# A change to a kernel

A Trainium2 kernel in Tile. Each change is traced through the code before it is run; then its result is given, and at the end why.

## The inputs

From the reference program:

~~~python
D_MODEL = 2048
BATCH = 1
SEQ = 512
DEPTH = 1
ATTN_HEAD_DIM = 64
D_ATTN = D_MODEL // 2
N_ATTN_HEADS = D_ATTN // ATTN_HEAD_DIM
ROT_DIM = ATTN_HEAD_DIM // 4
ROPE_THETA = 500000.0
DILATED_PATTERNS = ((128, 1), (512, 4), (2048, 16))
ATTN_BLOCK = 128
SSM_HEAD_DIM = 64
D_SSM = D_MODEL // 2
N_SSM_HEADS = D_SSM // SSM_HEAD_DIM
SSM_GROUPS = 4
SSM_STATE = 128
CONV_WIDTH = 4
SSD_CHUNK = 128
D_CONV = D_SSM + 2 * SSM_GROUPS * SSM_STATE
DT_MIN = 1e-3
DT_MAX = 1e-1
D_MIX = D_ATTN + D_SSM
D_IN = 3 * D_ATTN + D_SSM + D_CONV + N_SSM_HEADS
N_MEM = 256
N_CROSS_HEADS = 4
CROSS_HEAD_DIM = 128
D_CROSS = N_CROSS_HEADS * CROSS_HEAD_DIM
D_FF = 4 * D_MODEL
EPS = 1e-6
kernel_name = "hymba_ssd_dilated_attn_memxattn_sqrelu"
_drawn_inputs = setup_inputs
def setup_inputs(seed: int = 0) -> dict:
    key = jax.random.key(seed)
    ks = jax.random.split(key, 26)
    f32 = jnp.float32
    def nrm(k, shape, scale):
        return jax.random.normal(k, shape, f32) * scale
    def gain(k, shape):
        return 1.0 + 0.02 * jax.random.normal(k, shape, f32)
    dt0 = jnp.exp(jax.random.uniform(ks[9], (DEPTH, N_SSM_HEADS), f32, math.log(DT_MIN), math.log(DT_MAX)))
    return {
        "x": nrm(ks[0], (BATCH, SEQ, D_MODEL), 1.0),
        "mem": nrm(ks[1], (BATCH, N_MEM, D_MODEL), 1.0),
        "positions": jnp.broadcast_to(jnp.arange(SEQ, dtype=jnp.int32), (BATCH, SEQ)),
        "g_mix": gain(ks[2], (DEPTH, D_MODEL)),
        "w_in": nrm(ks[3], (DEPTH, D_MODEL, D_IN), D_MODEL ** -0.5),
        "g_q": gain(ks[4], (DEPTH, ATTN_HEAD_DIM)),
        "g_k": gain(ks[5], (DEPTH, ATTN_HEAD_DIM)),
        "g_attn_out": gain(ks[6], (DEPTH, D_ATTN)),
        "conv_w": nrm(ks[7], (DEPTH, CONV_WIDTH, D_CONV), CONV_WIDTH ** -0.5),
        "conv_b": nrm(ks[8], (DEPTH, D_CONV), 0.02),
        "dt_bias": dt0 + jnp.log(-jnp.expm1(-dt0)),
        "a_log": jnp.log(jax.random.uniform(ks[10], (DEPTH, N_SSM_HEADS), f32, 1.0, 16.0)),
        "d_skip": 1.0 + 0.1 * jax.random.normal(ks[11], (DEPTH, N_SSM_HEADS), f32),
        "g_ssm_out": gain(ks[12], (DEPTH, D_SSM)),
        "w_out": nrm(ks[13], (DEPTH, D_MIX, D_MODEL), D_MIX ** -0.5),
        "g_cross": gain(ks[14], (DEPTH, D_MODEL)),
        "g_mem": gain(ks[15], (DEPTH, D_MODEL)),
        "w_cq": nrm(ks[16], (DEPTH, D_MODEL, D_CROSS), D_MODEL ** -0.5),
        "w_ckv": nrm(ks[17], (DEPTH, D_MODEL, 2 * D_CROSS), D_MODEL ** -0.5),
        "g_cq": gain(ks[18], (DEPTH, CROSS_HEAD_DIM)),
        "g_ck": gain(ks[19], (DEPTH, CROSS_HEAD_DIM)),
        "w_co": nrm(ks[20], (DEPTH, D_CROSS, D_MODEL), D_CROSS ** -0.5),
        "g_mlp": gain(ks[21], (DEPTH, D_MODEL)),
        "w_up": nrm(ks[22], (DEPTH, D_MODEL, D_FF), D_MODEL ** -0.5),
        "w_down": nrm(ks[23], (DEPTH, D_FF, D_MODEL), D_FF ** -0.5),
    }
def setup_inputs(seed=0):
    import zlib
    import numpy as np
    out = dict(_drawn_inputs(seed))
    spreads = {}
    factors = {'g_q': 5.86,
     'g_k': 5.041,
     'g_attn_out': 5.111,
     'conv_b': 3.896,
     'g_ssm_out': 5.409,
     'g_cross': 8.0,
     'g_mem': 8.0,
     'g_cq': 8.0,
     'g_ck': 8.0,
     'g_mlp': 10.027}
    for name, (base, spread) in spreads.items():
        noise = np.random.default_rng([zlib.crc32(name.encode()), seed]).standard_normal(out[name].shape)
        drawn = base * np.exp(spread * noise) if base else spread * noise
        out[name] = jnp.asarray(drawn.astype(out[name].dtype))
    for name, factor in factors.items():
        out[name] = (out[name] * factor).astype(out[name].dtype)
    return out
~~~

## The kernel

This version passes the check below. Parts that the changes do not touch are left out, as marked.

~~~python
from contextlib import ExitStack
import numpy as np
import concourse.bass as bass
import concourse.tile as tile
from concourse import mybir
from concourse._compat import with_exitstack
F32 = mybir.dt.float32
F32R = mybir.dt.float32r
I32 = mybir.dt.int32
AF = mybir.ActivationFunctionType
OP = mybir.AluOpType
AX = mybir.AxisListType
S = 512
D = 2048
NT = 4
NK = 16
# ... lines 17 to 22 stand in the diff
C_COL, C_ID, C_TRI, C_FREQ, C_SEL, C_ROW, C_MASK = 0, 192, 320, 448, 456, 472, 640
C_COLS = 1152
COL_VECTORS = (("g_mix", 16), ("g_cross", 16), ("g_mem", 16), ("g_mlp", 16), ("g_attn_out", 8), ("g_ssm_out", 8),
               ("g_cq", 1), ("g_ck", 1), ("conv_b", 16))
def pack_vectors(inputs):
# ... lines 28 to 30 left out
    for name, n in COL_VECTORS:
        c[:, o:o + n] = inputs[name][0].reshape(n, 128).T
        o += n
    for w in range(4):
        c[:, o:o + 16] = inputs["conv_w"][0, w].reshape(16, 128).T
        o += 16
    c[:, o:o + 8] = np.repeat(inputs["d_skip"][0].reshape(8, 2).T, 64, axis=0)
# ... lines 38 to 52 left out
def pack_rows(w, n):
    k, m = w.shape
    return np.ascontiguousarray(w.reshape(k // 256, 2, 128, m // n, n).transpose(3, 0, 2, 1, 4))
# ... lines 56 to 58 left out
def pack_up(w):
    k, m = w.shape
    t = w.reshape(k // 512, 2, 2, 128, m // 256, 2, 128).transpose(4, 0, 3, 5, 2, 1, 6)
    return np.ascontiguousarray(np.stack([t[:, :, :, 1, 0], t[:, :, :, 0, 0], t[:, :, :, 0, 1], t[:, :, :, 1, 1]], axis=3))
def pack(inputs):
    w = inputs["w_in"][0]
    v = np.concatenate([w[:, 2048:3072], w[:, 6144:6160]], axis=1)
    return {
        "vec": pack_vectors(inputs),
        "x": np.ascontiguousarray(inputs["x"][0]),
        "xT": np.ascontiguousarray(inputs["x"][0].T),
        "memT": np.ascontiguousarray(inputs["mem"][0].T.reshape(8, 2, 128, 256).transpose(0, 2, 1, 3)),
        "pos": np.ascontiguousarray(inputs["positions"][0].reshape(4, 128).T),
        "wqk": pack_rows(w[:, :2048], 512),
        "wv0": pack_rows(v[:, :320], 320),
        "wv1": pack_rows(v[:, 320:640], 320),
        "wv2": pack_rows(v[:, 640:], 400),
        "wzx": pack_cols(w[:, 3072:6144]),
        "wout": pack_rows(inputs["w_out"][0], 512),
        "wcq": pack_rows(inputs["w_cq"][0], 512),
# ... lines 79 to 89 stand in the diff
    cp = ctx.enter_context(tc.tile_pool(name="cp", bufs=1))
    wp = ctx.enter_context(tc.tile_pool(name="wp", bufs=2))
    dp = ctx.enter_context(tc.tile_pool(name="dp", bufs=1, space=bass.MemoryType.DRAM))
    sp = ctx.enter_context(tc.tile_pool(name="sp", bufs=4))
    pp = ctx.enter_context(tc.tile_pool(name="pp", bufs=8, space=bass.MemoryType.PSUM))
    bp = ctx.enter_context(tc.tile_pool(name="bp", bufs=NBUF))
    mixer = ExitStack()
# ... lines 97 to 104 stand in the diff
        return pp.tile([128, 512], F32, name=tag, tag=tag, bufs=MMB if tag == "mm" else 8 - MMB)
    def h3(ap, a):
        return ap.rearrange("p (a b) -> p a b", a=a)
    act.preload_act_table_set("natural_log_exp_and_others")
    cst = cp.tile([128, C_COLS], F32, name="cst")
    nc.sync.dma_start(cst[:, :C_ID], vec[:, :C_ID])
    ident = cst[:, C_ID:C_ID + 128]
    nmask = cst[:, C_MASK:C_MASK + 512]
    tri = cst[:, C_TRI:C_TRI + 128]
    ones = cp.tile([128, 128], F32, name="ones")
    nc.gpsimd.memset(ones, 1.0)
    for _ in range(WARM):
        pe.matmul(bank()[:, :128], ones, ones, start=True, stop=True)
# ... lines 118 to 124 left out
    c_attn, c_ssm, c_ck, c_cb, dsk = (cols[n] for n in ("g_attn_out", "g_ssm_out", "g_ck", "conv_b", "d_skip"))
    c_cw = [cols[f"w{i}"] for i in range(4)]
    gq_b, gk_b = cst[:, C_ROW:C_ROW + 64], cst[:, C_ROW + 64:C_ROW + 128]
# ... lines 128 to 136 left out
        dve.scalar_tensor_tensor(dst, t, 1.5, y, op0=OP.add, op1=OP.mult)
    def rsqrt_bank(ps, n):
        v, y, t = big(), big(), big()
        dve.tensor_scalar(v, ps, 1.0 / n, EPS, op0=OP.mult, op1=OP.add)
        act.activation(y, v, AF.Ln)
        act.activation(y, y, AF.Exp, scale=-0.5)
        act.activation(t, y, AF.Square)
        dve.scalar_tensor_tensor(t, t, -0.5, v, op0=OP.mult, op1=OP.mult)
        dve.scalar_tensor_tensor(y, t, 1.5, y, op0=OP.add, op1=OP.mult)
        return y
    def split(src, w=512):
        hi, lo = big(F32R), big(F32R)
        act.activation(hi[:, :w], src, AF.Copy)
        dve.tensor_tensor(lo[:, :w], src, hi[:, :w].bitcast(F32), OP.subtract)
        return hi, lo
    def split_scaled(ps, col, w=512):
        hi, lo = big(F32R), big(F32R)
        act.activation(hi[:, :w], ps, AF.Copy, scale=col)
        dve.scalar_tensor_tensor(lo[:, :w], ps, col, hi[:, :w].bitcast(F32), op0=OP.mult, op1=OP.subtract)
        return hi, lo
    def load(src):
        a, n = src.shape[1], src.shape[2]
        raw = wp.tile([128, 1024], F32, name="wr", tag="wr", bufs=WR)[:, :a * n]
        nc.sync.dma_start(h3(raw, a), src)
        return raw, a, a * n
    def weights(src):
        with tc.high_priority(PRI):
            raw, a, n = src if isinstance(src, tuple) else load(src)
            hi = wp.tile([128, 1024], F32R, name="wh", tag="wh", bufs=WH)[:, :n]
            lo = wp.tile([128, 1024], F32R, name="wl", tag="wl", bufs=WH)[:, :n]
            act.activation(hi, raw, AF.Copy)
            dve.tensor_tensor(lo, raw, hi.bitcast(F32), OP.subtract)
        return h3(hi, a), h3(lo, a)
    def mm3(ps, l, r, start, stop):
# ... lines 171 to 179 stand in the diff
            ahd = ahead[k // 2] if k // 2 < len(ahead) else w[k // 2]
# ... lines 181 to 191 stand in the diff
        nk = len(acts)
        for k in range(0, nk, 8):
            wh, wl = weights(w[k // 8])
            for kk in range(8):
                mm3(ps, (wh[:, kk, :], wl[:, kk, :]), acts[k + kk], k + kk == 0, k + kk == nk - 1)
        return ps
    def transposes(dst, srcs):
        for i, src in enumerate(srcs):
            pe.transpose(dst[:, i * 128:i * 128 + src.shape[0]], src, ident)
    def token_sums(sq, nt):
        p, s = bank(), small(nt, "ts")
        for t in range(nt):
            pe.matmul(p[:, t:t + 1], sq[:, t * 128:t * 128 + 128], onec, start=True, stop=True)
        dve.tensor_copy(s, p[:, :nt])
        return s
    xt_raw, ahead, ahead_1 = [], [], []
    pos_i = cp.tile([128, 4], I32, name="pos_i")
    first = wp.tile([128, 1024], F32, name="wr", tag="wr", bufs=WR)
    ahead.append((first, 2, 1024))
    for d in range(NK):
        xt_raw.append(big())
# ... lines 213 to 219 stand in the diff
            nc.sync.dma_start(cst[:, C_ID:], vec[:, C_ID:])
    hT = []
    rx = cp.tile([128, 4], F32, name="rx")
    rx2 = cp.tile([128, 4], F32, name="rx2")
    rb = cp.tile([128, 512], F32, name="rb")
    def split_h(i):
        if i == 0:
            hi = wp.tile([128, 1024], F32R, name="wh", tag="wh", bufs=WH)
            lo = wp.tile([128, 1024], F32R, name="wl", tag="wl", bufs=WH)
            ahead[0] = h3(hi, 2), h3(lo, 2)
        for d in range(2 * i, 2 * i + 2):
            hT.append(split_scaled(xt_raw[d], c_mix[:, d:d + 1]))
            if i == 0:
                w = slice(d * 512, d * 512 + 512)
                act.activation(hi[:, w], first[:, w], AF.Copy)
                dve.tensor_tensor(lo[:, w], first[:, w], hi[:, w].bitcast(F32), OP.subtract)
    sel = cp.tile([32, 16], F32R, name="sel")
    def first_chunk(i):
        for d in range(2 * i, 2 * i + 2):
            act.activation(xt_raw[d], xt_raw[d], AF.Square)
# ... lines 240 to 262 left out
    def ts(out_, in_, a, b=None, op0=OP.mult, op1=OP.add):
# ... lines 264 to 274 left out
    for e in (24, 17, 10):
# ... lines 276 to 279 left out
        r_ += [ts(jk, ang, 2.0 ** -e, MAGIC), ts(jk, jk, MAGIC, op0=OP.subtract), stt(ang, jk, -(2.0 ** e), ang),
               ts(red, jk, m_hi) if e == 24 else stt(red, jk, m_hi, red), stt(red, jk, m_lo, red)]
    r_ += [tt(ang, ang, red, OP.add), ts(jk, ang, 1.0 / TWO_PI, MAGIC), ts(jk, jk, MAGIC, op0=OP.subtract)]
    p1 = 6.28125
    p2 = float(np.round((TWO_PI - p1) * 2.0 ** 21) / 2.0 ** 21)
    p3 = float(TWO_PI - p1 - p2)
    r_ += [stt(ang, jk, -pc, ang) for pc in (p1, p2, p3)]
    r_ += [ts(ang, ang, 0.25), tt(zz, ang, ang), ts(sn, zz, 1.0 / 362880.0)]
    r_ += [stt(sn, sn, cf, zz, OP.add, OP.mult) for cf in (-1.0 / 5040.0, 1.0 / 120.0, -1.0 / 6.0)]
    r_ += [stt(sn, sn, 1.0, ang, OP.add, OP.mult), ts(cs, zz, -1.0 / 3628800.0)]
    r_ += [stt(cs, cs, cf, zz, OP.add, OP.mult) for cf in (1.0 / 40320.0, -1.0 / 720.0, 1.0 / 24.0, -0.5)]
    r_ += [ts(cs, cs, 1.0, op0=OP.add)]
    for _ in range(2):
        r_ += [tt(zz, sn, sn), stt(sn, sn, 2.0, cs, OP.mult, OP.mult), ts(cs, zz, -2.0, 1.0)]
    r_ += [cpy(rope_c[:, :, i, :], h3(cs, 4)) for i in range(2)]
# ... lines 295 to 301 stand in the diff
            with tc.manual_schedule():
                ps = gemm_rows(hT, wqk[0], ahead=ahead, hooks=(split_h, first_chunk))
            token_norm()
        sq = small(32, "sqh")
        qn = []
        for t in range(NT):
            q, b = big(), big()
            qn.append(q)
            act.activation(q, ps[t], AF.Copy)
            act.activation(b, q, AF.Square)
            dve.tensor_reduce(sq[:, t * 8:t * 8 + 8], h3(b, 8), AX.X, OP.add)
        rs = small(32, "rs")
        rxb = rx[:, :, None].to_broadcast([128, 4, 8])
        dve.tensor_tensor(h3(sq, 4), h3(sq, 4), rx2[:, :, None].to_broadcast([128, 4, 8]), OP.mult)
        rsqrt(rs, sq, 64)
        dve.tensor_tensor(h3(rs, 4), h3(rs, 4), rxb, OP.mult)
        for t in range(NT):
            q3 = h3(qn[t], 8)
            dve.tensor_tensor(q3, q3, rs[:, t * 8:t * 8 + 8, None].to_broadcast([128, 8, 64]), OP.mult)
            dve.tensor_tensor(q3, q3, g_b[:, None, :].to_broadcast([128, 8, 64]), OP.mult)
            q4 = q3[:, :, 0:16].rearrange("p h (a b) -> p h a b", a=2)
            ta, tb = small(128, "ta"), small(128, "tb")
            ta4 = ta.rearrange("p (h a b) -> p h a b", h=8, a=2)
            tb4 = tb.rearrange("p (h a b) -> p h a b", h=8, a=2)
            dve.tensor_tensor(ta4, q4, rope_c[:, t, None, :, :].to_broadcast([128, 8, 2, 8]), OP.mult)
            for i in range(2):
# ... lines 328 to 333 stand in the diff
            o = big()
# ... lines 335 to 348 stand in the diff
            if h0 == 10:
                dve.scalar_tensor_tensor(dtr[:, t, :], ps[t][:, 384:400], rx[:, t:t + 1], dtb, op0=OP.mult, op1=OP.add)
            for h in range(nh):
                V[t, h0 + h] = b[:, h * 64:h * 64 + 64]
    dt = cp.tile([128, 4, 16], F32, name="dt")
    dtf, dtrf = dt.rearrange("p a b -> p (a b)"), dtr.rearrange("p a b -> p (a b)")
    u, s1, z1, p1t = small(64, "u"), small(64, "s1"), small(64, "z1"), small(64, "p1")
    act.activation(u, dtrf, AF.Abs)
    act.activation(u, u, AF.Exp, scale=-1.0)
    dve.tensor_scalar(z1, u, 2.0, None, op0=OP.add)
# ... lines 359 to 362 left out
    for kk in (17, 15, 13, 11, 9, 7, 5, 3):
        dve.scalar_tensor_tensor(p1t, p1t, 1.0 / kk, z1, op0=OP.add, op1=OP.mult)
    dve.scalar_tensor_tensor(p1t, p1t, 1.0, s1, op0=OP.add, op1=OP.mult)
# ... lines 366 to 374 left out
    p = bank()
# ... lines 376 to 378 left out
    dve.tensor_tensor(ddtf, p[:, 64:128], acsf, OP.subtract)
# ... lines 380 to 385 left out
    act.activation(a2r, acs, AF.Copy)
    dve.tensor_copy(a2[:, :, 0:16], a2r.bitcast(F32))
    dve.tensor_tensor(a2[:, :, 16:32], acs, a2r.bitcast(F32), OP.subtract)
    p = bank()
    for t in range(NT):
        pe.transpose(p[0:32, t * 128:t * 128 + 128], a2[:, t, :], ident)
# ... lines 392 to 398 stand in the diff
            P = []
# ... lines 400 to 406 stand in the diff
                                         nmx[:, t:t + 1])
                act.activation(b[:, :n], b[:, :n], AF.Exp, scale=-1.0, bias=nmx[:, t:t + 1],
                               accum_out=den[:, t:t + 1])
            rd = small(4, "rd")
            dve.reciprocal(rd, den)
            for t in range(NT):
                n = (t + 1) * 128
                dve.tensor_scalar(P[t][:, :n], P[t][:, :n], rd[:, t:t + 1], None, op0=OP.mult)
            for grp in ((0,), (1, 3), (2,)):
                p, o = bank(), 0
                b = big()
                for kb in grp:
                    PT[a, kb] = b[:, o:o + 512 - kb * 128]
                    for t in range(kb, NT):
                        pe.transpose(p[:, o:o + 128], P[t][:, kb * 128:kb * 128 + 128], ident)
# ... lines 422 to 440 left out
    def conv(ps, ci):
        b, r_ = big(), big()
        dve.tensor_tensor(r_, ps, rb, OP.mult)
        act.activation(b, r_, AF.Identity, bias=c_cb[:, ci:ci + 1], scale=c_cw[3][:, ci:ci + 1])
        for s in range(1, 4):
            dve.scalar_tensor_tensor(b[:, s:], r_[:, :512 - s], c_cw[3 - s][:, ci:ci + 1], b[:, s:],
                                     op0=OP.mult, op1=OP.add)
# ... lines 448 to 451 left out
    for j in range(8):
        attention(j)
        g = j // 2
        if j % 2 == 0:
# ... lines 456 to 461 stand in the diff
        BS[g] = big()
        act.activation(BS[g][:, :384], p[:, :384], AF.Copy)
        p = bank()
        for c in range(4):
            cs_ = slice(c * 128, c * 128 + 128)
# ... lines 467 to 473 stand in the diff
            act.activation(q, b, AF.Square)
            if acc is None:
                acc = q
            else:
# ... lines 478 to 488 stand in the diff
        dve.tensor_tensor(zt, zp, rb, OP.mult)
        e = silu_gate(zt)
        dve.tensor_tensor(zt, zt, e, OP.mult)
        p = bank()
        transposes(p, [xt[:, c * 128:c * 128 + 128] for c in range(4)])
        xd, xdd = scratch(), scratch()
# ... lines 495 to 499 left out
        st = bank()
        for c in range(3):
            cs_ = slice(c * 128, c * 128 + 128)
            pe.matmul(st[:, cs_], BS[g][:, cs_], xdd[:, cs_], start=True, stop=True)
        H = scratch()
# ... lines 505 to 530 left out
        for c in range(4):
# ... lines 532 to 535 left out
            for a in range(2):
                o = c * 128 + a * 64
                if c:
                    pe.matmul(y[64 * a:64 * a + 64, cs_], H[:, o - 128:o - 64], Ce[a][:, cs_], start=False, stop=True)
        dve.scalar_tensor_tensor(xt, xt, dsk[:, j:j + 1], y, op0=OP.mult, op1=OP.add)
        dve.tensor_tensor(xt, xt, zt, OP.mult)
        return xt
    Y = []
    prev = None
    for j in range(9):
        if j < 8:
            xt = conv(gemm_cols(hT, wzx[8 + j]), j)
            zp = gemm_cols(hT, wzx[j])
        if prev:
# ... lines 550 to 557 stand in the diff
    ss2 = cp.tile([128, 16], F32, name="ss2")
    ss3 = cp.tile([128, 16], F32, name="ss3")
    x2d = dp.tile([4, 4, 128, 512], F32, name="x2d")
    x3d = dp.tile([4, 4, 128, 512], F32, name="x3d")
    def residual(b, ps, t, n, ss_, dst):
        q = big()
# ... lines 564 to 570 stand in the diff
        for t in range(NT):
            xr.append(big())
            nc.sync.dma_start(xr[t], x[t * 128:t * 128 + 128, n * 512:n * 512 + 512])
        ps = gemm_rows(cat, wout[n])
        for t in range(NT):
            residual(xr[t], ps[t], t, n, ss2, x2d)
        for i in range(4):
# ... lines 578 to 583 stand in the diff
        rsqrt(r, s4, D)
        dve.tensor_scalar(v, s4, 1.0 / D, EPS, op0=OP.mult, op1=OP.add)
        return r, v
    def split_to(hi, lo, src):
        act.activation(hi, src, AF.Copy)
        dve.tensor_tensor(lo, src, hi.bitcast(F32), OP.subtract)
    H0, H1 = slice(0, 256), slice(256, 512)
    order = [wcq[0, 0]]
    for k in range(8):
        order += [wcq[0, k + 1] if k < 7 else wckv[0, 0], wco[k // 2, k % 2]]
    order += [wckv[0, k] for k in range(1, 8)] + [wckv[1, k] for k in range(8)]
    raws, wts, cow = [], [], []
    def fetch():
        if len(raws) < len(order):
            raws.append(load(order[len(raws)]))
    def take():
        p = len(wts) + len(cow) // 2
        if p == len(order):
            return
        if p % 2 or p > 16 or p == 0:
            wts.append(weights(raws[p]))
        else:
            cow.extend(split(raws[p][0][:, i * 512:i * 512 + 512]) for i in range(2))
# ... lines 607 to 617 stand in the diff
    r2, v2 = row_rstd(ss2)
    memT, msq = [], []
    def mem_unit(k):
        b = big()
        nc.gpsimd.dma_start(h3(b, 2), memT_d[k])
        mh, ml = big(F32R), big(F32R)
        for i, m in enumerate((H0, H1)):
            g = c_mem[:, 2 * k + i:2 * k + i + 1]
            act.activation(mh[:, m], b[:, m], AF.Copy, scale=g)
            dve.scalar_tensor_tensor(ml[:, m], b[:, m], g, mh[:, m].bitcast(F32), op0=OP.mult, op1=OP.subtract)
            memT.append((mh[:, m], ml[:, m]))
        act.activation(b, b, AF.Square)
        if k:
            dve.tensor_tensor(msq[0], msq[0], b, OP.add)
        else:
            msq.append(b)
# ... lines 634 to 663 left out
    P, qcT, kcT = {}, [], []
# ... lines 665 to 671 left out
        dve.tensor_reduce(nm, h3(s, 2), AX.X, OP.max, negate=True)
# ... lines 673 to 684 left out
    def probs_T(h):
        pt = []
        for m in range(2):
# ... lines 688 to 690 left out
            if m:
                act.activation(b, p, AF.Copy)
            else:
                dve.tensor_copy(b, p)
            pt.append(b)
        return pt
    def weighted(h, pt, vc):
        p = bank("mm")
        for m in range(2):
            pe.matmul(p, vc[m][:, h * 128:h * 128 + 128], pt[m], start=m == 0, stop=m == 1)
        return split(p)
    XF = []
    def forms_T(n, xr):
        for j in range(4):
            p = bank("aux" if n % 2 else "mm")
            transposes(p, [xr[t][:, j * 128:j * 128 + 128] for t in range(NT)])
# ... lines 707 to 718 stand in the diff
            hl_ = split(src)
            out_ += [tuple(a[:, H] for a in hl_) for H in (H0, H1)]
        XF.append(out_)
    def load_rows(n):
        xr = []
        for t in range(NT):
            xr.append(big())
            nc.gpsimd.dma_start(xr[t], x2d[t, n])
        return xr
    def third_out(n, xr, ps):
        xs = []
        for t in range(NT):
            dve.tensor_tensor(xr[t], xr[t], ps[t], OP.add)
# ... lines 732 to 737 stand in the diff
        for t in range(NT):
# ... lines 739 to 750 stand in the diff
        shi = wq.tile([128, 1024], F32R, name="sh", tag="sh")
        act.activation(hi[:, :768], raw[:, 256:], AF.Copy)
        s1, s2, s3, s4 = (sw[:, 256 * i:256 * i + 256] for i in range(4))
        dve.tensor_tensor(s1, w21, w22, OP.add)
        dve.tensor_tensor(s2, s1, w11, OP.subtract)
        dve.tensor_tensor(s3, w11, w21, OP.subtract)
        dve.tensor_tensor(s4, w12, s2, OP.subtract)
        act.activation(shi, sw, AF.Copy)
        lo = wp.tile([128, 1024], F32R, name="wl", tag="wl", bufs=WH)
        slo = wq.tile([128, 1024], F32R, name="sl", tag="sl")
        dve.tensor_tensor(lo[:, :768], raw[:, 256:], hi[:, :768].bitcast(F32), OP.subtract)
        dve.tensor_tensor(slo, sw, shi.bitcast(F32), OP.subtract)
        wf = [tuple(h3(a[:, 256 * i:256 * i + 256], 2) for a in (hi, lo)) for i in range(3)]
# ... lines 764 to 788 stand in the diff
    c2 = cp.tile([128, 4], F32, name="c2")
    uw, uf = [], []
    with tc.manual_schedule():
        ps = [bank("mm") for _ in range(NT)]
        for k in range(8):
# ... lines 794 to 797 left out
        psk = [bank() for _ in range(2)]
        for k in range(8):
            take()
            if k == 0:
                dve.tensor_tensor(msq[0][:, H0], msq[0][:, H0], msq[0][:, H1], OP.add)
# ... lines 803 to 816 left out
        for k in range(8):
# ... lines 818 to 821 left out
            if k == 1:
                head_scale(kc, head_rstd(sq), range(2))
                xr = [load_rows(0)]
# ... lines 825 to 846 left out
        for n in range(4):
# ... lines 848 to 853 left out
            if n:
                xc = list(forms_T(n - 1, xs))
                hl = big(F32R), big(F32R)
# ... lines 857 to 871 left out
        for d in range(2):
            up_products(pu, 0, d, uf[0])
        uf.append(up_forms(uw[2]))
        xc = list(forms_T(3, xs))
        hl = big(F32R), big(F32R)
        forms(xc[0], xc[1], hl, H0)
        third_sums(3, xr[3])
        for d in range(2):
            up_products(pu, 1, d, uf[1])
        uf.append(up_forms(uw[3]))
        forms(xc[2], xc[3], hl, H1)
        for q in (2, 3):
            for d in range(2):
                up_products(pu, q, d, uf[q])
    up_out(0, pu)
# ... lines 887 to 931 stand in the diff
    nc = _bacc.Bacc("TRN2", target_bir_lowering=False, num_devices=1)
    arrays, args = {}, []
    packed = pack({k: np.asarray(v) for k, v in inputs.items()})
    for name in _ARRAYS:
        a = packed[name]
        arrays[f"in_{name}_dram"] = a
        args.append(nc.dram_tensor(f"in_{name}_dram", a.shape, mybir.dt.from_np(a.dtype), kind="ExternalInput").ap())
    args.append(nc.dram_tensor("out_0_dram", (1, S, D), F32, kind="ExternalOutput").ap())
    with tile.TileContext(nc) as tc:
        tile_layer(tc, *args)
    r = _run(nc, [arrays], core_ids=[0])
    return r.results[0]["out_0_dram"]
~~~

## The check

Each version is built for the chip and then run in the instruction-level simulator with its race detector on. The run must end, and the outputs must be finite and agree with the reference within bounds. A version can fail by a data race, a semaphore race, a deadlock, NaN or inf, wrong values, a read of memory that it has not written, or a refusal by the build. The simulator fills memory that was never written with NaN and refuses most reads of bytes that still belong to an earlier tile. Tile gives a tile its slot at its first write; tiles of one tag take their slots in the order in which the code first writes them, while other ready work may be reordered; a deadlock over slots is found when the kernel is built. The race detector takes semaphore waits and drains, with what follows from them, as order. Queue order serves between TensorE's matmuls and transposes, except in the row-tile case below; on another engine it does not order a compute instruction's write after an earlier compute instruction's read, whatever the distance. It also counts as data races, when nothing orders them, two engines on one PSUM bank and 32-partition quadrant, reads included; two matmuls from different row tiles of one tiling mode into one bank and quadrant; and two Pool instructions in which different Q7 cores both read or both write the same 16 partitions, the cores being counted from each operand's start partition. A wait on an engine's compute instruction covers its earlier compute instructions. Most reads of SBUF or PSUM bytes last written under another tensor's name are refused, padding included.

## Change 1, to the kernel above

~~~diff
--- before.py
+++ after.py
@@ -17,6 +17,7 @@
 NH = 16
 FF = 8192
 FCH = 1024
+DS = 1024
 EPS = 1e-6
 MAGIC = 12582912.0
 TWO_PI = 2.0 * np.pi
@@ -79,11 +80,12 @@
         "wckv": pack_rows(inputs["w_ckv"][0], 512),
         "wco": pack_rows(inputs["w_co"][0], 512),
         "wup": pack_up(inputs["w_up"][0]),
-        "wdown": pack_rows(inputs["w_down"][0], 512),
+        "wds": pack_up(inputs["w_down"][0][:, :DS]),
+        "wdp": pack_rows(inputs["w_down"][0][:, DS:], 512),
     }
 @with_exitstack
-def tile_layer(ctx, tc, vec, x, xT, memT_d, pos, wqk, wv0, wv1, wv2, wzx, wout, wcq, wckv, wco, wup, wdown,
-               out):
+def tile_layer(ctx, tc, vec, x, xT, memT_d, pos, wqk, wv0, wv1, wv2, wzx, wout, wcq, wckv, wco, wup, wds, wdp,
+               out, dump=None):
     nc = tc.nc
     act, dve, pe = nc.scalar, nc.vector, nc.tensor
     out = out[0]
@@ -97,8 +99,8 @@
     bq = mixer.enter_context(tc.tile_pool(name="bq", bufs=NBUFQ))
     def big(dtype=F32):
         return bp.tile([128, 512], dtype, name="b", tag="b")
-    def scratch():
-        return bq.tile([128, 512], F32, name="q", tag="q")
+    def scratch(dtype=F32):
+        return bq.tile([128, 512], dtype, name="q", tag="q")
     def small(w, name="s"):
         return sp.tile([128, w], F32, name=name, tag=f"s{w}", bufs=4 if w > 32 else 12)
     def bank(tag="aux"):
@@ -171,9 +173,11 @@
         pe.matmul(ps, l[0], r[0], start=start, stop=False)
         pe.matmul(ps, l[0], r[1], start=False, stop=False)
         pe.matmul(ps, l[1], r[0], start=False, stop=stop)
-    def gemm_rows(acts, w, nt=NT, ahead=(), hooks=None):
+    def tile_order(nt, last):
+        return [(kk, t) for t in range(nt) for kk in range(2)] if last else [(kk, t) for kk in range(2) for t in range(nt)]
+    def gemm_rows(acts, w, nt=NT, ahead=(), hooks=None, banks=None):
         n, nk = w.shape[3], 2 * w.shape[0]
-        ps = [bank("mm") for _ in range(nt)]
+        ps = banks or [bank("mm") for _ in range(nt)]
         for k in range(0, nk, 2):
             if hooks:
                 hooks[0](k // 2)
@@ -181,11 +185,10 @@
             wh, wl = ahd if isinstance(ahd, tuple) and len(ahd) == 2 else weights(ahd)
             if hooks:
                 hooks[1](k // 2)
-            for kk in range(2):
-                for t in range(nt):
-                    ts = slice(t * 128, t * 128 + 128)
-                    mm3(ps[t][:, :n], (acts[k + kk][0][:, ts], acts[k + kk][1][:, ts]),
-                        (wh[:, kk, :], wl[:, kk, :]), k + kk == 0, k + kk == nk - 1)
+            for kk, t in tile_order(nt, k == nk - 2):
+                ts = slice(t * 128, t * 128 + 128)
+                mm3(ps[t][:, :n], (acts[k + kk][0][:, ts], acts[k + kk][1][:, ts]),
+                    (wh[:, kk, :], wl[:, kk, :]), k + kk == 0, k + kk == nk - 1)
         return ps
     def gemm_cols(acts, w):
         ps = bank("mm")
@@ -213,7 +216,7 @@
         nc.sync.dma_start(xt_raw[d], xT[d * 128:d * 128 + 128, :])
         if d < 2:
             nc.sync.dma_start(first[:, d * 512:d * 512 + 512], wqk[0, 0, :, d])
-        elif d in (3, 5, 10, 13):
+        elif d in (3, 5):
             ahead.append(load(wqk[0, len(ahead)]))
         if d == 3:
             nc.sync.dma_start(pos_i, pos)
@@ -295,7 +298,7 @@
     r_ += [ts(rope_s[:, :, 0, :], h3(sn, 4), -1.0), cpy(rope_s[:, :, 1, :], h3(sn, 4))]
     n_ = -(-len(r_) // 6)
     rope_steps = [[], *(r_[i * n_:(i + 1) * n_] for i in range(6)), []]
-    def qk_chunk(i, g_b, dst):
+    def qk_chunk(i, g_b):
         if i:
             ps = gemm_rows(hT, wqk[i], ahead=ahead_1 if i == 1 else ())
         else:
@@ -328,6 +331,8 @@
                 dve.tensor_tensor(tb4[:, :, i, :], q4[:, :, 1 - i, :],
                                   rope_s[:, t, None, i, :].to_broadcast([128, 8, 8]), OP.mult)
             dve.tensor_tensor(q4, ta4, tb4, OP.add)
+        return qn
+    def qk_T(qn, dst):
         for j in range(4):
             p = bank()
             transposes(p, [qn[t][:, j * 128:j * 128 + 128] for t in range(NT)])
@@ -335,14 +340,18 @@
             act.activation(o, p, AF.Copy)
             dst.append(o)
     qT, kT = [], []
-    qk_chunk(0, gq_b, qT)
-    qk_chunk(1, gq_b, qT)
-    qk_chunk(2, gk_b, kT)
-    qk_chunk(3, gk_b, kT)
+    qn_ = None
+    for i in range(4):
+        qn = qk_chunk(i, gq_b if i < 2 else gk_b)
+        if i:
+            qk_T(qn_, qT if i < 3 else kT)
+        qn_ = qn
     V = {}
     dtr = cp.tile([128, 4, 16], F32, name="dtr")
     for h0, nh, w in ((0, 5, wv0), (5, 5, wv1), (10, 6, wv2)):
         ps = gemm_rows(hT, w[0])
+        if h0 == 5:
+            qk_T(qn_, kT)
         for t in range(NT):
             b = big()
             act.activation(b[:, :nh * 64], ps[t][:, :nh * 64], AF.Copy, scale=rx[:, t:t + 1])
@@ -392,7 +401,18 @@
     act.activation(acsT, p[0:32, :], AF.Copy)
     O = []
     def attention(j):
-        PT = {}
+        PT, Q, K = {}, [], []
+        kl = scratch(F32R)
+        for a in range(2):
+            hs, os = (slice(64 * b, 64 * b + 64) for b in (a, 1 - a))
+            q_, k_ = scratch(F32R), scratch(F32R)
+            act.activation(q_[hs, :], qT[j][hs, :], AF.Copy)
+            dve.tensor_tensor(q_[os, :], qT[j][hs, :], q_[hs, :].bitcast(F32), OP.subtract)
+            act.activation(k_[hs, :], kT[j][hs, :], AF.Copy)
+            act.activation(k_[os, :], kT[j][hs, :], AF.Copy)
+            dve.tensor_tensor(kl[hs, :], kT[j][hs, :], k_[hs, :].bitcast(F32), OP.subtract)
+            Q.append(q_)
+            K.append(k_)
         for a in range(2):
             hs = slice(64 * a, 64 * a + 64)
             nmx, den = small(4, "nmx"), small(4, "den")
@@ -400,7 +420,9 @@
             for t in range(NT):
                 n = (t + 1) * 128
                 s = bank()
-                pe.matmul(s[:, :n], qT[j][hs, t * 128:t * 128 + 128], kT[j][hs, :n], start=True, stop=True)
+                m, ts = max(n, 256), slice(t * 128, t * 128 + 128)
+                pe.matmul(s[:, :m], Q[a][:, ts], K[a][:, :m], start=True, stop=False)
+                pe.matmul(s[:, :m], Q[a][hs, ts], kl[hs, :m], start=False, stop=True)
                 b = big()
                 P.append(b)
                 dve.tensor_tensor_reduce(b[:, :n], s[:, :n], nmask[:, 512 - n:512], 1.0, 3e38, OP.add, OP.min,
@@ -456,6 +478,7 @@
             BT[g] = conv(gemm_cols(hT, wzx[16 + g]), 8 + g)
         else:
             CT[g] = conv(gemm_cols(hT, wzx[20 + g]), 12 + g)
+    if dump: dump("O", O)
     for g in range(4):
         p = bank()
         transposes(p, [BT[g][:, c * 128:c * 128 + 128] for c in range(3)])
@@ -467,7 +490,7 @@
             pe.matmul(p[:, cs_], BT[g][:, cs_], CT[g][:, cs_], start=True, stop=True)
         CB[g] = big()
         dve.tensor_tensor(h3(CB[g], 4), h3(p, 4), tri[:, None, :].to_broadcast([128, 4, 128]), OP.mult)
-    def norm_cols(tiles, cols_, n):
+    def norm_row(tiles, n):
         acc = None
         for b in tiles:
             q = big()
@@ -478,11 +501,12 @@
                 dve.tensor_tensor(acc, acc, q, OP.add)
         p = bank()
         pe.matmul(p, ones, acc, start=True, stop=True)
-        r = rsqrt_bank(p, n)
+        return rsqrt_bank(p, n)
+    def norm_cols(tiles, cols_, r):
         for i, b in enumerate(tiles):
             dve.scalar_tensor_tensor(b, b, cols_[:, i:i + 1], r, op0=OP.mult, op1=OP.mult)
-    norm_cols(O, c_attn, 1024)
-    cat = [split(b) for b in O]
+    rO = norm_row(O, 1024)
+    cat, catY = [], []
     def ssd(j, xt, zp):
         g = j // 2
         zt = big()
@@ -550,8 +574,12 @@
             Y.append(ssd(j - 1, *prev))
             if j % 2 == 0:
                 g = (j - 1) // 2
-                norm_cols(Y[2 * g:2 * g + 2], c_ssm[:, 2 * g:2 * g + 2], 256)
+                norm_cols(Y[2 * g:2 * g + 2], c_ssm[:, 2 * g:2 * g + 2], norm_row(Y[2 * g:2 * g + 2], 256))
+                catY += [split(b) for b in Y[2 * g:2 * g + 2]]
+            norm_cols(O[j - 1:j], c_attn[:, j - 1:j], rO)
+            cat.append(split(O[j - 1]))
         prev = (xt, zp)
+    if dump: dump("Yn", Y)
     mixer.close()
     wq = ctx.enter_context(tc.tile_pool(name="wq", bufs=WQ, reuse_waits="tile"))
     xres = {}
@@ -564,7 +592,8 @@
         dve.tensor_tensor(b, b, ps, OP.add)
         act.activation(q, b, AF.Square, accum_out=ss_[:, 4 * t + n:4 * t + n + 1])
         act.dma_start(dst[t, n], b)
-    cat += [split(b) for b in Y]
+    if dump: dump("On", O)
+    cat += catY
     x2T = []
     for n in range(4):
         xr = []
@@ -578,6 +607,7 @@
             p = bank()
             transposes(p, [xr[t][:, i * 128:i * 128 + 128] for t in range(NT)])
             x2T.append(split_scaled(p, c_cross[:, 4 * n + i:4 * n + i + 1]))
+        if dump: dump("x2_%d" % n, xr)
     def row_rstd(ss_):
         s4, r, v = small(4, "s4"), cp.tile([128, 4], F32, name="rr", tag="rr", bufs=2), cp.tile([128, 4], F32, name="rv", tag="rv", bufs=2)
         dve.tensor_reduce(s4, h3(ss_, 4), AX.X, OP.add)
@@ -607,11 +637,10 @@
         fetch()
     def mms(ps, acts, i, k, nk):
         wh, wl = wts[i]
-        for kk in range(2):
-            for t in range(len(ps)):
-                ts = slice(t * 128, t * 128 + 128)
-                mm3(ps[t], (acts[2 * k + kk][0][:, ts], acts[2 * k + kk][1][:, ts]), (wh[:, kk, :], wl[:, kk, :]),
-                    k + kk == 0, 2 * k + kk == 2 * nk - 1)
+        for kk, t in tile_order(len(ps), k == nk - 1):
+            ts = slice(t * 128, t * 128 + 128)
+            mm3(ps[t], (acts[2 * k + kk][0][:, ts], acts[2 * k + kk][1][:, ts]), (wh[:, kk, :], wl[:, kk, :]),
+                k + kk == 0, 2 * k + kk == 2 * nk - 1)
     for _ in range(3):
         fetch()
     take()
@@ -707,12 +736,15 @@
             xc = big()
             act.activation(xc, p, AF.Copy, scale=c_mlp[:, 4 * n + j:4 * n + j + 1])
             yield xc
-    def forms(xa, xb, hl, half):
+    def sums(xa, xb):
         f1, f2 = big(), big()
         dve.tensor_tensor(f1[:, H0], xa[:, H1], xa[:, H0], OP.subtract)
         dve.tensor_tensor(f1[:, H1], xb[:, H1], f1[:, H0], OP.subtract)
         dve.tensor_tensor(f2[:, H0], xb[:, H1], xa[:, H1], OP.subtract)
         dve.tensor_tensor(f2[:, H1], xb[:, H0], f1[:, H1], OP.subtract)
+        return f1, f2
+    def forms(xa, xb, hl, half):
+        f1, f2 = sums(xa, xb)
         out_ = [tuple(a[:, half] for a in hl)]
         split_to(*out_[0], xa[:, H0])
         for src in (xb, f1, f2):
@@ -732,6 +764,7 @@
             xs.append(big())
             act.activation(xs[t], xr[t], AF.Copy, scale=r2[:, t:t + 1])
             act.dma_start(x3d[t, n], xr[t])
+        if dump: dump("x3_%d" % n, xr)
         return xs
     def third_sums(n, xr):
         q = big()
@@ -739,12 +772,11 @@
             act.activation(q, xr[t], AF.Square, accum_out=ss3[:, 4 * t + n:4 * t + n + 1])
     prods = ((0, 0, 0, H0), (1, 1, 0, H1), (2, 6, 1, H0), (3, 3, 1, H1), (4, 4, 2, H0), (5, 5, 2, H1), (6, 2, 3, H0))
     adr = [dp.tile([128, 512], F32, name=f"a{f}") for f in range(FF // 128)]
-    def up_weights(f, q):
+    def up_weights(f, q, w=wup):
         raw = wp.tile([128, 1024], F32, name="wr", tag="wr", bufs=WR)
-        nc.sync.dma_start(raw, wup[f, q].rearrange("p a b c -> p (a b c)"))
-        return f, q, raw
-    def up_forms(w):
-        f, q, raw = w
+        nc.sync.dma_start(raw, w[f, q].rearrange("p a b c -> p (a b c)"))
+        return raw
+    def up_forms(raw):
         w21, w11, w12, w22 = (raw[:, 256 * i:256 * i + 256] for i in range(4))
         hi = wp.tile([128, 1024], F32R, name="wh", tag="wh", bufs=WH)
         sw = wq.tile([128, 1024], F32, name="sw", tag="sw")
@@ -764,25 +796,30 @@
         return wf + [tuple(h3(a[:, 256 * i:256 * i + 256], 2) for a in (shi, slo)) for i in range(4)]
     def up_bank(f):
         return [bank("aux" if f % 2 else "mm") for _ in range(4)]
-    def up_products(ps, q, d, wf):
+    def up_products(ps, q, d, wf, forms_=None, nq=4):
         for wi, xi, b, H in prods:
-            w, xf = wf[wi], XF[2 * q + d][xi]
-            st, sp_ = q == 0 and d == 0 and H is H0, q == 3 and d == 1
+            w, xf = wf[wi], (forms_ or XF)[2 * q + d][xi]
+            st, sp_ = q == 0 and d == 0 and H is H0, q == nq - 1 and d == 1
             pe.matmul(ps[b][:, H], w[0][:, d], xf[0], start=st, stop=False, skip_group_check=True)
             pe.matmul(ps[b][:, H], w[0][:, d], xf[1], start=False, stop=False, skip_group_check=True)
             pe.matmul(ps[b][:, H], w[1][:, d], xf[0], start=False, stop=sp_, skip_group_check=True)
-    def up_out(f, ps):
-        p1, p2, p4, p5, p6, p7, p3 = (ps[b][:, H] for _, _, b, H in prods)
-        s, u, oa, ob = big(), big(), big(), big()
-        act.activation(s[:, H0], p1, AF.Copy)
-        dve.tensor_tensor(oa[:, H0], p2, s[:, H0], OP.add)
-        dve.tensor_tensor(u[:, H0], p6, s[:, H0], OP.add)
+    def combine(banks, copy):
+        p1, p2, p4, p5, p6, p7, p3 = (banks[b][:, H] for _, _, b, H in prods)
+        u, oa, ob = big(), big(), big()
+        if copy:
+            s = big()
+            act.activation(s[:, H0], p1, AF.Copy)
+            p1 = s[:, H0]
+        dve.tensor_tensor(oa[:, H0], p2, p1, OP.add)
+        dve.tensor_tensor(u[:, H0], p6, p1, OP.add)
         dve.tensor_tensor(u[:, H1], p7, u[:, H0], OP.add)
-        dve.tensor_tensor(s[:, H1], p5, u[:, H0], OP.add)
+        dve.tensor_tensor(u[:, H0], p5, u[:, H0], OP.add)
         dve.tensor_tensor(ob[:, H1], p5, u[:, H1], OP.add)
         dve.tensor_tensor(ob[:, H0], p4, u[:, H1], OP.add)
-        dve.tensor_tensor(oa[:, H1], p3, s[:, H1], OP.add)
-        for i, o in enumerate((oa, ob)):
+        dve.tensor_tensor(oa[:, H1], p3, u[:, H0], OP.add)
+        return oa, ob
+    def up_out(f, ps):
+        for i, o in enumerate(combine(ps, True)):
             act.activation(o, o, AF.Relu)
             act.activation(o, o, AF.Square)
             act.dma_start(adr[2 * f + i], o)
@@ -887,45 +924,134 @@
     r3, _ = row_rstd(ss3)
     dve.tensor_tensor(c2, r3, r3, OP.mult)
     dve.tensor_tensor(c2, c2, v2, OP.mult)
-    for f in range(1, FF // 256):
+    LAST = FF // 256 - 1
+    for f in range(1, LAST):
         ps = up_bank(f)
         for q in range(4):
             wf = up_forms(up_weights(f, q))
             for d in range(2):
                 up_products(ps, q, d, wf)
         up_out(f, ps)
-    acc = {}
-    for f in range(FF // FCH):
-        aT = []
-        for i in range(FCH // 128):
-            H = slice(i % 2 * 512, i % 2 * 512 + 512)
-            if f or i >= 4:
-                b, hi, lo = big(), big(F32R), big(F32R)
+    NC, NP = FF // FCH, FCH // 256
+    steps = [("U", 0, LAST, q, 4) for q in range(4)]
+    for c in range(NC):
+        for g in ("P0", "S0", "S1", "P1", "S2", "S3") if c < NC - 1 else ("P0", "S0", "S1", "S2", "S3", "P1"):
+            n = 4 if g[0] == "P" else FCH // 512
+            steps += [(g[0], c, int(g[1]), q, n) for q in range(n)]
+    raws, wts, banks, acc, accs = {}, {}, {}, {}, {}
+    araw, aT, AF_ = {}, {}, {}
+    tags = [1]
+    def load_step(i):
+        if i < len(steps):
+            kind, c, j, q, n = steps[i]
+            if kind == "P":
+                raws[i] = load(wdp[j, c * n + q])
             else:
-                if i % 2 == 0:
-                    wide = [wq.tile([128, 1024], dt_, name=n, tag=n) for n, dt_ in (("sw", F32), ("sh", F32R), ("sl", F32R))]
-                b, hi, lo = (w[:, H] for w in wide)
-            nc.sync.dma_start(b, adr[f * FCH // 128 + i])
-            split_to(hi, lo, b)
-            aT.append((hi, lo))
-        for n in range(4):
-            if f == 0:
+                raws[i] = up_weights(j, c * n + q, wup if kind == "U" else wds)
+    def prep_step(i):
+        if i < len(steps):
+            wts[i] = weights(raws.pop(i)) if steps[i][0] == "P" else up_forms(raws.pop(i))
+    def mm_step(i):
+        kind, c, j, q, n = steps[i]
+        if q == 0:
+            tags[0] += 1
+            banks[kind, c, j] = [bank("mm" if tags[0] % 2 else "aux") for _ in range(4)]
+        ps, w = banks[kind, c, j], wts.pop(i)
+        if kind == "P":
+            if c == 0 and q == 0:
                 for t in range(NT):
-                    acc[t, n] = big()
-                    nc.sync.dma_start(acc[t, n], x3d[t, n])
-            ps = gemm_rows(aT, wdown[n, f * FCH // 256:(f + 1) * FCH // 256])
+                    acc[t, j] = big()
+                    nc.sync.dma_start(acc[t, j], x3d[t, j + DS // 512])
+            for kk, t in tile_order(NT, q == n - 1):
+                ts = slice(t * 128, t * 128 + 128)
+                mm3(ps[t], tuple(a[:, ts] for a in aT[c, q][kk]), (w[0][:, kk, :], w[1][:, kk, :]),
+                    q + kk == 0, q == n - 1 and kk == 1)
+        else:
+            for d in range(2):
+                up_products(ps, q, d, w, None if kind == "U" else [AF_[c, k] for k in range(NP)], n)
+    def evac_step(i):
+        kind, c, j, q, n = steps[i]
+        if i < 0 or q < n - 1:
+            return
+        ps = banks.pop((kind, c, j))
+        if kind == "U":
+            up_out(j, ps)
+        elif kind == "P":
             for t in range(NT):
-                dve.scalar_tensor_tensor(acc[t, n], ps[t], c2[:, t:t + 1], acc[t, n], op0=OP.mult, op1=OP.add)
-                if f == FF // FCH - 1:
-                    nc.sync.dma_start(out[t * 128:t * 128 + 128, n * 512:n * 512 + 512], acc[t, n])
+                dve.scalar_tensor_tensor(acc[t, j], ps[t], c2[:, t:t + 1], acc[t, j], op0=OP.mult, op1=OP.add)
+                if c == NC - 1:
+                    o = DS + j * 512
+                    nc.sync.dma_start(out[t * 128:t * 128 + 128, o:o + 512], acc[t, j])
+        else:
+            if c == 0:
+                accs[j] = [big() for _ in range(3)]
+                accs[j].append(big() if j % 2 == 0 else accs[j - 1][3][:, H1])
+            for b in range(4):
+                w = slice(0, 512 if b < 3 else 256)
+                if c:
+                    dve.tensor_tensor(accs[j][b][:, w], ps[b][:, w], accs[j][b][:, w], OP.add)
+                else:
+                    act.activation(accs[j][b][:, w], ps[b][:, w], AF.Copy)
+    def a_load(c, p):
+        araw[c, p] = [big(), big()]
+        for k in range(2):
+            nc.sync.dma_start(araw[c, p][k], adr[c * FCH // 128 + 2 * p + k])
+    def a_split(c, p):
+        aT[c, p] = [split(b) for b in araw[c, p]]
+    def a_forms(c, p):
+        hl = aT[c, p] + [split(f) for f in sums(*araw.pop((c, p)))]
+        fs = [tuple(a[:, H] for a in p_) for p_ in hl for H in (H0, H1)]
+        AF_[c, p] = fs[:1] + fs[2:]
+    o2s = {}
+    def cols_sum(j):
+        o2s[j] = combine(accs[j], False)
+    def cols_out(j):
+        o2 = o2s[j]
+        for tp in range(2):
+            p, r = bank("mm" if tags[0] % 2 == 0 else "aux"), big()
+            for i in range(2):
+                t, h = 2 * tp + i, slice(256 * i, 256 * i + 256)
+                nc.sync.dma_start(r[:, h], x3d[t, j // 2, :, j % 2 * 256:j % 2 * 256 + 256])
+                for k in range(2):
+                    pe.transpose(p[:, 256 * i + 128 * k:256 * i + 128 * k + 128], o2[k][:, t * 128:t * 128 + 128], ident)
+                dve.scalar_tensor_tensor(r[:, h], p[:, h], c2[:, t:t + 1], r[:, h], op0=OP.mult, op1=OP.add)
+                nc.sync.dma_start(out[t * 128:t * 128 + 128, j * 256:j * 256 + 256], r[:, h])
+    tasks = {}
+    for c in range(NC):
+        b = 4 + 16 * c
+        for at, fn, p in ((-8, a_load, 0), (-8, a_load, 1), (-7, a_split, 0), (-7, a_forms, 0), (-6, a_split, 1),
+                          (-6, a_forms, 1), (0, a_load, 2), (0, a_load, 3), (1, a_split, 2), (1, a_forms, 2),
+                          (2, a_split, 3), (2, a_forms, 3)) if c else (
+                         (-3, a_load, 0), (-3, a_load, 1), (-2, a_split, 0), (-1, a_load, 2), (-1, a_split, 1), (-1, a_forms, 0),
+                         (0, a_load, 3), (0, a_split, 2), (1, a_split, 3), (1, a_forms, 1), (2, a_forms, 2), (3, a_forms, 3)):
+            tasks.setdefault(b + at, []).append((fn, c, p))
+    for at, fn, j in ((0, cols_sum, 0), (0, cols_sum, 1), (1, cols_sum, 2), (1, cols_out, 0), (2, cols_out, 1),
+                      (2, cols_sum, 3), (3, cols_out, 2), (3, cols_out, 3)):
+        tasks.setdefault(len(steps) - 4 + at, []).append((fn, j))
+    def run_steps(a, b):
+        for i in range(a, b):
+            load_step(i + 2)
+            prep_step(i + 1)
+            for t in tasks.get(i, ()):
+                t[0](*t[1:])
+            evac_step(i - 1)
+            mm_step(i)
+    load_step(0)
+    load_step(1)
+    prep_step(0)
+    with tc.manual_schedule():
+        run_steps(0, MAN)
+    run_steps(MAN, len(steps))
+    evac_step(len(steps) - 1)
 NBUF = 68
 NBUFQ = 12
 WR, WH, WQ = 3, 2, 2
 MMB = 4
 WARM = 12
+MAN = 0
 PRI = 100
 _ARRAYS = ("vec", "x", "xT", "memT", "pos", "wqk", "wv0", "wv1", "wv2", "wzx", "wout", "wcq", "wckv", "wco",
-           "wup", "wdown")
+           "wup", "wds", "wdp")
 def kernel(**inputs):
     import concourse.bacc as _bacc
     from concourse.bass_utils import run_bass_kernel_spmd as _run
~~~

### Trace

1. Hunks in order.
 - `DS`, `wds`/`wdp`: w_down split at column 1024; new inputs; `dump=None`.
 - `scratch(dtype)`: tag "q" also holds F32R.
 - `tile_order`: the last K pair of `gemm_rows`/`mms` runs t-outer.
 - `ahead`: loads only at d=3, 5.
 - `qk_chunk`/`qk_T`: transposes are delayed by one chunk; `qn` lives longer (tag "b").
 - `attention`: F32R split scores in scratch, width `m`.
 - `norm_row`/`norm_cols`, `cat`/`catY`: splits move into the ssd loop.
 - `sums`, `up_weights`, `up_forms`, `combine`: refactored.
 - Tail: a 132-step pipeline with tags mm/aux, wr/wh/wl, sw/sh/sl and b.

2. `tile_order`. At k == nk-2 the pairs run (0,0),(1,0),(0,1),(1,1)… Each bank still receives kk=0 before kk=1; start needs k+kk==0, stop the final pair. `ts` is a local slice. Closed.

3. `ahead`. It starts with `first`, then `load(wqk[0, 1])` at d=3 and `load(wqk[0, 2])` at d=5, so its length is 3 and WR is 3. From k//2=3 on, `w[k // 2]` is loaded at once. Indices agree.

4. `qk_T`. The loop transposes chunks 0, 1 into qT at i=1, 2, chunk 2 into kT at i=3, and chunk 3 into kT at h0==5, before attention. Both lists reach 8. Large tiles at h0==5: 32 (hT) + 8 (qT) + 4 (kT) + 4 (qn) + 4 (V) = 52 plus temporaries, under 68.

5. Attention bytes. For a=0, hs=0:64 and os=64:128. `q_[hs]` is hi, `q_[os]` is q minus hi; both DVE inputs start at hs and only the output moves. `k_` holds hi in both halves; `kl[hs]` is the low part. The first matmul, K=128, gives qhi·khi + qlo·khi; the second, K=64, adds qhi·klo. At t=0, n=128 and m=256: columns 128..255 are computed from written data and not read, since the DVE takes `s[:, :n]`. All moving columns are written 512 wide. No unwritten read.

6. Do the two matmuls into one bank conflict as row tiles? One uses 128 rows, the other a 64-row tile: different tiling modes, while the check names different row tiles of one mode. The a=0 and a=1 small tiles use separate live `s` tiles; between owners of a bank stands the DVE read. Start is set only on the first, covering the same columns and quadrants; as the Trainium skill's PSUM page states, the second then accumulates where bits are set. Closed.

7. Scratch slots: `kl` and two pairs are 5 per j, with 12 slots. j=2 needs slots from j=0, whose readers are score matmuls earlier in the code. No cycle.

8. ssd loop. At j=1..8 `norm_cols(O[j-1:j], …)` then `split(O[j - 1])`; `catY` grows at j=2,4,6,8 for Y pairs 0..3. Final cat is 8+8 = 16 in the old order, `cat += catY`. `rO` reads every O before any is scaled. Tiles early in j=6: hT 32, cat 10, O 3, catY 8, Y 1, rO 1, two groups of BS/CB/CT 6, xt 1 = 62, then conv 2 and ssd temporaries, about 67. At j=7 the start is 63, but hT's last readers are that iteration's gemms, earlier than ssd(6). Some ssd lines are left out; the printed ones fit.

9. `combine`. u0 is p6+p1, u1 = p7+u0, then u0 becomes p5+u0 after u1 has read it; ob1 = p5+u1, ob0 = p4+u1, oa1 = p3+u0. This equals the old algebra. With copy, each DVE instruction has one PSUM input, as the PSUM page requires; without, all are SBUF.

10. Steps. U is 0..3; c starts at b=4+16c; c=7 starts at 116, its S3 is 126,127 and P1 is 128..131; total 132. Weights: P reads `wdp[j, 4c+q]` (32 chunks of 256 rows), S reads `wds[j, 2c+q]` (16 of 512). `pack_up` rows are 512q+256d+128·half, matching pair 2q+d and blocks `adr[8c+2p+k]`. `fs[:1] + fs[2:]` drops xa's H1, leaving the seven in the order prods uses. With nq=2, stop is at q=1, d=1. Start is on each bank's H0 product, which precedes its H1 product.

11. Task timing. c=0: splits of pairs 0..3 at steps 2,3,4,5 against P uses at 4,5,6,7; forms at 3,5,6,7 against S0 at 8. c≥1: pairs 2 and 3 split at b+1 and b+2, used at b+2 and b+3. `adr` 62, 63 come from `up_out(31)` at step 4, long before their loads.

12. Slots of wp: prep(i+1) precedes mm(i), so two wh/wl (and sh/sl) are live, with 2 slots; their predecessors were read by mm(i-1). wr holds at most three. Closed.

13. Can tag "b" lock? U: XF is 56, but each U step is the last reader of 14, so step 3 has room. Steady c≥1 at offset 10: acc 8 + accs 14 + current pairs 32 + next pair 0's 8 + araw 2 + aT of pair 1's 4 = 68, and `sums` then needs f1. Its slot comes when S3's first step (offset 14) ends pairs 0 and 1. Do offsets 10..14 need a later "b" tile? P and S evacuations for c≥1 write existing acc/accs; preps use wp and wq. So that work proceeds ahead of f1, `run_steps(MAN, …)` being outside manual scheduling. A stall, not a cycle. c=0→1: accs for j=2, 3 come later, and 63 is reached at step 14 before them, so S2 evacuation at 18 fits. Closed.

14. Banks. U takes aux (tag 2) after f=30's mm; groups alternate, each evacuated before the tag returns. P1 of c=7 is tag 50, aux; `cols_out` then takes mm, freed by S3's evacuation at 128. `cols_sum(3)` is at 130, after that. `accs[1][3]` is `accs[0][3][:, H1]`, a 256-wide view, and only its H0 is used.

15. `cols_out`: x3d column block j//2, offset j%2·256, out columns 256j: agrees. P outputs use x3d[j+2] and o=1024+512j. The DVE read of one half and the transpose of the other share a bank, which Tile serialises.

16. `with tc.manual_schedule(): run_steps(0, MAN)` is empty as MAN=0; no printed line shows that an empty block is refused.

17. Weighing: no fault found. The riskiest access is f1's slot in `sums` at a full tag "b", closed by S3's matmuls needing no new "b" tile. The forecast is a pass, with slot pressure as the leading residual risk.

Verdict before the run: it passes the check (chance of passing: 76 in 100).

### Result

The version passed the check.

## Why change 1 passed

A near version deadlocked:

~~~text
DeadlockException: Deadlock detected!
Tile wr_140 (needed by I-141, InstDMACopy from kernel.py::162) is waiting for a slot of tag 'wr' (without tag= or offset=, a tile's tag is its name) of pool 'wp' (bufs=3); all of that tag's slots are held by wr_107, wr_120, wr_128.
If the tiles on a line above must be live at the same time, raise bufs= for their tag or give some of them another tag.
  line 1050, in kernel: with tile.TileContext(nc) as tc:
~~~

From that version to this one (the hunks that bear on the fault; 7 others are left out):

~~~diff
--- before.py
+++ after.py
@@ -212,15 +212,14 @@
     first = wp.tile([128, 1024], F32, name="wr", tag="wr", bufs=WR)
     ahead.append((first, 2, 1024))
-    with tc.manual_schedule():
-        for d in range(NK):
-            xt_raw.append(big())
-            nc.sync.dma_start(xt_raw[d], xT[d * 128:d * 128 + 128, :])
-            if d < 2:
-                nc.sync.dma_start(first[:, d * 512:d * 512 + 512], wqk[0, 0, :, d])
-            elif d in (3, 5, 10, 13):
-                ahead.append(load(wqk[0, len(ahead)]))
-            if d == 3:
-                nc.sync.dma_start(pos_i, pos)
-                nc.sync.dma_start(cst[:, C_ID:], vec[:, C_ID:])
+    for d in range(NK):
+        xt_raw.append(big())
+        nc.sync.dma_start(xt_raw[d], xT[d * 128:d * 128 + 128, :])
+        if d < 2:
+            nc.sync.dma_start(first[:, d * 512:d * 512 + 512], wqk[0, 0, :, d])
+        elif d in (3, 5):
+            ahead.append(load(wqk[0, len(ahead)]))
+        if d == 3:
+            nc.sync.dma_start(pos_i, pos)
+            nc.sync.dma_start(cst[:, C_ID:], vec[:, C_ID:])
     hT = []
     rx = cp.tile([128, 4], F32, name="rx")
~~~

The change could most easily have broken at the prefetch loop. Tag "wr" has `WR` = 3 slots. The passing version writes `first`, then loads `elif d in (3, 5)`: three tiles, all fitting. The next printed "wr" load, `w[3]` in chunk 0, stands inside `tc.manual_schedule()` but after `split_h(0)` has read `first`, so a slot can come free.

The near version wrapped the loop in `with tc.manual_schedule():` and kept `elif d in (3, 5, 10, 13)`. Its fourth tile, at d=10, is wr_140; wr_107, wr_120 and wr_128 are likely `first` and the loads at d=3 and d=5. The numbering fits: after wr_128 come its DMA, two ids each for d=6 to 9, and two for d=10, which is 11 ids, then wr_140. The readers that release those slots (`split_h`, `weights`) come after the block, and manual order appears not to pass the waiting load. The build therefore stopped, and no program existed for a chip.

The kernel before the change also had those four loads, five tiles with `first`, at `WR` = 3, but no manual block around the loop, so other ready work could proceed, and it passed. Two loads inside a manual block, or the near version without its manual block, are not run. The rule, a slot at first write, comes from the check's text and the message.

The trace in hindsight. The outcome was reached for sound reasons. Step 3 decided it: "its length is 3 and WR is 3" recounts correctly (`first`, d=3, d=5). It did not follow when `first` is released, nor ask what order the loads are held to. Recounts agree: 132 steps, 62 and 63 tiles in step 8, 68 in step 13, tag 50 in step 14.

Step 8 rested partly on left-out ssd lines, as it said; step 3 did not mention `ahead_1`, whose filling is not printed. The pass settles the doubts on tag "b" (step 13), scratch slots (step 7), the two-matmul score bank (step 6) and the empty manual block (step 16), as far as the check goes.

To carry over. When a change alters prefetch loads or puts them under manual order, count the tiles of that tag written before the first reader in code order against `bufs`; here a fourth "wr" tile in a manual block with three slots deadlocked, while without that block three tiles, and five in the kernel before the change, built.
